# A change to a kernel

A Trainium2 kernel in raw Bass. Each change is traced through the code before it is run; then its result is given, and at the end why.

## The inputs

From the reference program:

~~~python
D_MODEL = 1024
BATCH = 1
SEQ = 512
DEPTH = 1
CHUNK = 64
N_LEFT_CHUNKS = 8
BAND = (N_LEFT_CHUNKS + 1) * CHUNK
A_HEADS = 8
A_HEAD_DIM = 64
A_WIDTH = A_HEADS * A_HEAD_DIM
REL_CLIP = 256
B_HEADS = 8
B_HEAD_DIM = 64
B_WIDTH = B_HEADS * B_HEAD_DIM
IDX_HEADS = 8
IDX_DIM = 32
TOPK_MAX = 256
Q_BLOCK = 128
ROPE_THETA = 500000.0
ROT_DIM_B = B_HEAD_DIM // 4
ROT_DIM_IDX = IDX_DIM // 4
EPS = 1e-6
NEG = -1e30
SPLIT_SIZES = (
    A_WIDTH, A_WIDTH, A_WIDTH, A_WIDTH,
    B_WIDTH, B_HEAD_DIM, B_HEAD_DIM, B_WIDTH,
    IDX_HEADS * IDX_DIM, IDX_DIM, IDX_HEADS,
    D_MODEL, D_MODEL,
)
IN_WIDTH = sum(SPLIT_SIZES)
DEPTH_2 = 2
N_MIXERS = 2
N_A_LAYERS = (DEPTH_2 + 1) // 2
N_B_LAYERS = DEPTH_2 // 2
HG_HEADS = 6
HG_KDIM = 128
HG_VDIM = 128
HG_CHUNK = 64
HG_F = HG_HEADS * HG_KDIM
HG_V = HG_HEADS * HG_VDIM
MLA_HEADS = 6
MLA_Q_LORA = 384
MLA_KV_LORA = 256
MLA_NOPE = 128
MLA_ROPE = 64
MLA_QK = MLA_NOPE + MLA_ROPE
MLA_VDIM = 128
ROPE_THETA_2 = 10000.0
MIX_W = 768
def setup_inputs(seed=0):
    out = dict(first_inputs(seed))
    for name, value in second_inputs(seed + 1).items():
        if name != "x":
            out[name + "_2"] = value
    return out
def setup_inputs(seed=0):
    import zlib
    import numpy as np
    out = dict(_drawn_inputs(seed))
    spreads = {}
    factors = {'norm_gain': 3.452,
     'b_merge': 8.0,
     'rel_bias': 5.569,
     'mix_norm_g_2': 3.402,
     'ffn_norm_g_2': 2.84,
     'mem_norm_g_2': 8.0,
     'mem_q_norm_g_2': 8.0,
     'mem_k_norm_g_2': 8.0,
     'conv_b_2': 2.913,
     'hg_lb_logits_2': 2.902,
     'hg_out_norm_g_2': 4.622,
     'mla_qa_norm_g_2': 8.0,
     'mla_kva_norm_g_2': 8.0,
     'mla_q_norm_g_2': 8.0,
     'mla_k_norm_g_2': 8.0}
    for name, (base, spread) in spreads.items():
        noise = np.random.default_rng([zlib.crc32(name.encode()), seed]).standard_normal(out[name].shape)
        drawn = base * np.exp(spread * noise) if base else spread * noise
        out[name] = __import__('jax').numpy.asarray(drawn.astype(out[name].dtype))
    for name, factor in factors.items():
        out[name] = (out[name] * factor).astype(out[name].dtype)
    return out
~~~

## The kernel

This version passes the check below. Parts that the changes do not touch are left out, as marked.

~~~python
import itertools
from contextlib import ExitStack
import numpy as np
import concourse.bass as bass
from concourse import mybir
F32 = mybir.dt.float32
F32R = mybir.dt.float32r
I32 = mybir.dt.int32
I8 = mybir.dt.int8
ALU = mybir.AluOpType
ACT = mybir.ActivationFunctionType
P = 128
TOK = 512
# ... lines 14 to 22 left out
DH = 64
NHEAD = 8
IDXH = 8
IDXD = 32
# ... lines 27 to 31 left out
RING = 4
SPLIT = 2
SLAB = 1024
# ... lines 35 to 46 left out
        self.slabs, self.banks, self.kts, self.empties = slabs, banks, kts, empties
# ... lines 48 to 50 left out
def plan_stream():
    jobs, emptied, place, before, n, u, at_ = {}, [], [], [], 0, 0, 0
    count = {"act": 0, "dve": 0}
    latest = {}
    def add(name, nslab, nbank, kts, who, among=(0, 1, 2, 3)):
# ... lines 56 to 58 left out
        for _ in range(nbank):
# ... lines 60 to 62 left out
            at_ = at_ % len(among) + 1
# ... lines 64 to 77 left out
    at_ = 0
    for k in range(KD):
        add(f"za{k}", 1, 1, KD, "act", (2, 4))
    at_ = 0
# ... lines 82 to 99 left out
    at_ = 0
# ... lines 101 to 104 left out
    at_ = 0
# ... lines 106 to 129 left out
    at_ = 0
    add("uv1", 1, NT, 2, "act", (4, 3, 0, 1))
    at_ = 0
    ffn(1)
    return jobs, emptied, place, before, n
JOBS, EMPTIED, PLACE, BEFORE, NSLAB = plan_stream()
# ... lines 136 to 156 left out
HEADS, GROUPS = plan_heads()
# ... lines 158 to 174 left out
def build(nc, stream, xt_in, memt_in, pars, convp, consts, rope_tabs, toep, masks8, resets, cz_in, pos_in, out):
    with ExitStack() as ctx:
        BASE = 16512
        KB = 1024
        def at(name, shape, kb, dt=F32):
            return nc.alloc_sbuf_tensor_at(name, shape, dt, offset=BASE + int(kb * KB))
        def bank(name):
            return ctx.enter_context(nc.psum_tensor(name, [P, TOK], F32))
        def sem(name):
            return ctx.enter_context(nc.semaphore(name))
# ... lines 185 to 187 left out
        RAW = at("RAW", [P, RING, SLAB], 48)
        WH = at("WH", [P, SPLIT, SLAB], 64, F32R)
        WL = at("WL", [P, SPLIT, SLAB], 72, F32R)
        CONST = at("CONST", [P, 7, P], 80)
        IDENT, ONES, BONES, ROTB, ROTI, ROTM, CHB = (CONST[:, i, :] for i in range(7))
# ... lines 193 to 201 left out
        TMP = at("TMP", [P, 2, TOK], 110)
        ST = at("ST", [P, 32], 114)
        NR = at("NR", [P, NT, 1], 114.25)
        HR = at("HR", [P, 2, 24, 1], 114.375)
        KS = at("KS", [P, 1, NT], 114.625)
        MX8 = at("MX8", [P, 8], 114.75)
        A0 = 115
        QA = at("QA", [P, 4, TOK], A0 + 0)
# ... lines 210 to 215 left out
        IQ = at("IQ", [P, 2, TOK], A0 + 48)
        IK = at("IK", [P, TOK], A0 + 52)
        COSI = at("COSI", [P, TOK], A0 + 54)
        SINI = at("SINI", [P, TOK], A0 + 56)
        KBT = at("KBT", [P, TOK], A0 + 58)
        COSB = at("COSB", [P, TOK], A0 + 60)
        SINB = at("SINB", [P, TOK], A0 + 62)
        VB = at("VB", [P, NT, DH], A0 + 64)
        IW = at("IW", [P, NT, IDXH], A0 + 65)
# ... lines 225 to 230 stand in the diff
        YBH = at("YBH", [P, 4, TOK], A0 + 24, F32R)
        MH = at("MH", [P, KD, TOK], A0 + 32, F32R)
        ML = at("ML", [P, KD, TOK], A0 + 48, F32R)
# ... lines 234 to 241 left out
        YH = at("YH", [P, KD, TOK], A0 + 0, F32R)
        YL = at("YL", [P, KD, TOK], A0 + 16, F32R)
        HB = at("HB", [P, HG, TOK], A0 + 0)
# ... lines 245 to 249 left out
        MSK = at("MSK", [P, 7 * DH + P], A0 + 72, I8)
        MSKI = at("MSKI", [P, 7 * DH + P], A0 + 76, I32)
# ... lines 252 to 260 left out
        QN = at("QN", [P, MLH, TOK], A0 + 0)
        KN = at("KN", [P, MLH, TOK], A0 + 16)
        QR = at("QR", [P, 3, TOK], A0 + 32)
# ... lines 264 to 268 left out
        ANG = at("ANG", [P, 3, TOK], A0 + 0)
# ... lines 270 to 275 left out
        COSM = at("COSM", [P, TOK], A0 + 80)
        SINM = at("SINM", [P, TOK], A0 + 82)
        POSI = at("POSI", [P, TOK], A0 + 84, I32)
        KPR = at("KPR", [P, TOK], A0 + 60)
        YLM = at("YLM", [P, 2, TOK], A0 + 68, F32R)
        HALF = [slice(0, DH), slice(DH, P)]
        def keys_and_queries(h, m):
            return bass.AP(tensor=HKQ[:, h, :].tensor, offset=TOK * h,
                           ap=[[2 * HG * TOK, P], [2 * m, TOK // (2 * m)], [HG * TOK + m, 2], [1, m]])
        DBS = ctx.enter_context(nc.psum_tensor("DB", [P, 4, TOK], F32))
        SC = [bank(f"SC{i}") for i in range(2)]
# ... lines 287 to 293 stand in the diff
        SUMS_AT = {"mk": (SC[0], 0), "qm0": (SC[0], 16), "hoa": (TB, 16), "hob": (TB, 32), "hoc": (TB, 40),
                   "qm1": (OB, 12), "qn": (SC[0], 28), "kn": (SC[0], 52)}
        KN0 = HEADS["kn0"][1][0]
        def square_at(idx):
# ... lines 298 to 310 left out
        raw_in = [sem(f"raw_in{i}") for i in range(RING)]
        hi_done = sem("hi_done")
        lo_done = sem("lo_done")
# ... lines 314 to 316 left out
        act_emptied = sem("act_emptied")
# ... lines 318 to 351 left out
        vb_turned = sem("vb_turned")
# ... lines 353 to 357 left out
        sum_made = sem("sum_made")
        x_back = sem("x_back")
        squared = sem("squared")
        scaled = sem("scaled")
# ... lines 362 to 367 stand in the diff
        iacc_done = sem("iacc_done")
        qk_done = sem("qk_done")
        bm_done = sem("bm_done")
        exp_done = sem("exp_done")
# ... lines 372 to 403 left out
        dve_chain = sem("dve_chain")
# ... lines 405 to 413 left out
        OUT2 = (OB, DB[3])
        EX = (DB[2], DB[3])
        HOUT = (OB[:, :], OB[:, :], DB[0], SC[0][:, :], SC[1][:, :], OB[:, :])
        MOUT = ((OB, OB), (TB, TB))
# ... lines 418 to 422 left out
        def flipped(s):
            if s["kind"] == "m0":
                return TB[:, :].rearrange("p (e w) -> p e w", e=2), PT[:, 0, :].rearrange("p (e w) -> p e w", e=2)
# ... lines 426 to 450 left out
        def steps_m(l):
            q = QM if l == 0 else QM1
            for p in range(2):
                for i in range(NT):
                    for e in range(2):
                        r = slice(DH * e, DH * e + DH)
                        h = 2 * p + e
                        c = 8 * p + 2 * i + e
                        yield dict(rq=RQM[:, c:c + 1], both=RQM[:, c - e:c - e + 2], qk=[(q[r, p, P * i:P * i + P], MKT[l][r, p, :])], w=MEM,
                                   bias=CZ[:, 0:MEM],
                                   v=[MVT[l][:, s, DH * h:DH * h + DH] for s in range(2)],
                                   bank=MOUT[l][p], o=MOUT[l][p][r, P * i:P * i + P], first=(i == 0 and e == 0), last=(i == NT - 1 and e == 1),
                                   kind=f"m{l}", grp=p)
        def steps_l():
            for j in range(0, MLH, 2):
                for i in range(NT):
                    for e in range(2):
# ... lines 468 to 470 left out
                        yield dict(rq=HR[:, GROUPS["qn"][0] % 2, c, :],
                                   both=HR[:, GROUPS["qn"][0] % 2, c - e:c - e + 2, 0], qk=[(QN[:, h, P * i:P * i + P], KN[:, h, 0:w]),
                                       (QR[r, h // 2, P * i:P * i + P], KR[r, h // 2, 0:w])], w=w,
                                   bias=CZ[:, TOK - w:TOK],
                                   v=[MV[:, s, P * h:P * h + P] for s in range(i + 1)],
                                   bank=OUT2[e], o=OUT2[e][:, P * i:P * i + P], first=(i == 0), last=(i == NT - 1),
# ... lines 477 to 486 left out
        for name, it in (("ab", list(steps_a()) + list(steps_b())), ("m0", list(steps_m(0))),
                         ("lm", list(steps_lm()))):
# ... lines 489 to 506 left out
        def _(sp):
            sp.dma_start(RAW[:, 0, :], stream[0]).then_inc(raw_in[0], 16)
            for k in range(0, KD, 2):
                sp.dma_start(X[:, k, :], xt_in[k]).then_inc(x_in[k], 16)
                if k == 4:
                    sp.dma_start(RAW[:, 1, :], stream[1]).then_inc(raw_in[1], 16)
            sp.dma_start(CONST[:, :, :], consts).then_inc(consts_in, 16)
            for j in range(2, RING):
                sp.dma_start(RAW[:, j, :], stream[j]).then_inc(raw_in[j], 16)
            for i, t in enumerate((COSI, SINI, COSB, SINB)):
# ... lines 517 to 523 stand in the diff
                                 ).then_inc(raw_in[j], 16)
            for n in range(NSLAB // RING * RING, NSLAB):
                sp.wait_ge(lo_done, n - RING + 1)
                sp.dma_start(RAW[:, n % RING, :], stream[n]).then_inc(raw_in[n % RING], 16)
            for m in range(KD):
                sp.wait_ge(dve_emptied, EMPTIED[JOBS[f"dn1{m}"].banks[0]][1])
                sp.dma_start(out[m], X[:, m, :]).then_inc(out_done, 16)
            sp.wait_ge(out_done, 16 * KD)
        @block.gpsimd
        def _(pool):
            def low(j, n):
                s = j % SPLIT
                pool.wait_ge(hi_done, n + 1)
                nc.gpsimd.tensor_tensor(WL[:, s, :], RAW[:, j, :], WH[:, s, :].bitcast(F32),
                                        ALU.subtract).then_inc(lo_done, 1)
            def lows(first, end):
                a, b = -(-first // RING), end // RING
                for n in range(first, a * RING):
                    low(n % RING, n)
                with pool.Fori(a, b) as it:
                    for j in range(RING):
                        low(j, it * RING + j)
                for n in range(b * RING, end):
                    low(n % RING, n)
            def low_in_halves(n):
                a, b = slice(0, SLAB // 2), slice(SLAB // 2, SLAB)
                pool.wait_ge(hi_half, HALVED.index(n) + 1)
                nc.gpsimd.tensor_tensor(WL[:, n % SPLIT, a], RAW[:, n % RING, a], WH[:, n % SPLIT, a].bitcast(F32),
                                        ALU.subtract).then_inc(lo_half, 1)
                pool.wait_ge(hi_done, n + 1)
                nc.gpsimd.tensor_tensor(WL[:, n % SPLIT, b], RAW[:, n % RING, b], WH[:, n % SPLIT, b].bitcast(F32),
                                        ALU.subtract).then_inc(lo_done, 1)
            s0 = JOBS["hg0"].slabs[0]
            nc.gpsimd.memset(QBT[:, :, :], 0.0).then_inc(turn_clear, 1)
# ... lines 558 to 596 left out
        def _(pe):
            mm = nc.tensor.matmul
            def wait_empty(u):
                if BEFORE[u] is not None:
                    who, c = EMPTIED[BEFORE[u]]
                    pe.wait_ge(act_emptied if who == "act" else dve_emptied, c)
# ... lines 603 to 605 left out
            def feature_tiles(name, hi, lo, n=TOK, xready=None, inputs=None):
# ... lines 607 to 610 left out
                for k in range(job.kts):
# ... lines 612 to 615 left out
                    elif k % 8 == 0 or sl in HALVED and k % 8 == 4:
                        pe.wait_ge(lo_done, sl + 1)
# ... lines 618 to 630 left out
            def packed_tiles(name, operands):
# ... lines 632 to 634 left out
                pe.wait_ge(lo_done, sl + 1)
                for a, (hi, lo) in enumerate(operands):
                    wait_empty(job.banks[a])
# ... lines 638 to 650 left out
            def token_tiles(name, hi, lo, n, tiles=NT, xready=None):
                job = JOBS[name]
                per = job.kts // len(job.slabs)
                for j, sl in enumerate(job.slabs):
                    s = sl % SPLIT
                    for kk in range(per):
# ... lines 657 to 659 left out
                        elif kk == (per // 2 if sl in HALVED else 0):
                            pe.wait_ge(lo_done, sl + 1)
                        if xready is not None:
                            pe.wait_ge(xl_done, xready + k + 1)
                        for t in range(tiles):
                            if k == 0:
                                wait_empty(job.banks[t])
# ... lines 667 to 685 left out
            def spread(o, src):
                for t in range(src.shape[-1] // P):
                    last = nc.tensor.transpose(o[:, P * t:P * t + P], src[:, P * t:P * t + P], IDENT)
# ... lines 689 to 695 left out
            def norm_spread(q, n=TOK):
                pe.wait_ge(rs_ready, rooted(q) + 1)
                if q == 3:
                    spread(OB, TMP[:, 0, 0:n]).then_inc(rs_spread, 1)
                else:
                    spread(SC[1], RS[:, 0:n]).then_inc(rs_spread, 1)
            def attention(seg, banks_read, beside=None, pieces=lambda k: 2 * (k >= 2), third=(), turned=()):
# ... lines 703 to 705 left out
                for k in range(n + 3):
                    if k < n:
# ... lines 708 to 714 left out
                        for a in range(len(pair[0]["qk"])):
                            for s in pair:
                                if s["kind"] == "m1" and s is pair[1]:
                                    pe.wait_ge(qk_done, s["g"])
                                last = mm(s["score"][:, 0:s["w"]], *s["qk"][a], start=(a == 0), stop=(a == len(s["qk"]) - 1))
# ... lines 720 to 723 left out
                    if k >= 3:
                        pair = seg[k - 3]
                        pe.wait_ge(pt_done, pair[0]["g"] // 2 + 1)
                        if pair[0]["first"] and pair[1]["left"]:
# ... lines 728 to 730 left out
                        for t in range(nv):
                            for e, s in enumerate(pair):
                                last = mm(s["o"], s["v"][t], pt[:, e, P * t:P * t + P], start=(t == 0), stop=(t == nv - 1))
                        last.then_inc(pv_done, 1)
                    if 2 <= k < n + 2:
# ... lines 736 to 742 left out
                            pe.wait_ge(nrm_done, s["g"] + 1)
                            for t in range(s["w"] // P):
                                last = nc.tensor.transpose(tb[:, e, P * t:P * t + P], PROB[s["g"] % 4][:, P * t:P * t + P], IDENT)
# ... lines 746 to 754 stand in the diff
                q0, names, m, nt = GROUPS[group]
                bank_, c0 = SUMS_AT[group]
                idxs = HEADS[names[a]][1]
                c = c0 + m * nt * a
                o, idx = bank_[:, c:c + m * nt], idxs[part]
                mat = BONES[:, 0:P:DH] if m == 2 else ONES[:, 0:1]
                sq = (TMP[:, int(names[a][2]) % 2, :] if group[:2] == "ho" else square_at(idx))[:, 0:P * nt]
                pe.wait_ge(hs_sq, idx + 1)
                if group == "qn":
                    o = bank_[:, c0 + 8 * (a // 2) + (a % 2) * (part == 0):c0 + 8 * (a // 2) + 8]
                    mat = BONES[:, 0:P:DH] if part else mat
                    sum_cols(o, sq, mat, part == 1 and a == 0, part == 0 and a == MLH - 1, 2).then_inc(hs_ss, 1)
                else:
                    sum_cols(o, sq, mat, part == 0, part == len(idxs) - 1).then_inc(hs_ss, 1)
            def head_spread(name, bank_=None):
# ... lines 770 to 775 left out
                src = HB[:, int(name[2]), :] if group[:2] == "ho" else RH[q % 2]
                if group == "mk":
                    c = slice(MEM * (q % 2), MEM * (q % 2) + MEM)
                    bank_, src = (SC[1], OB)[q // 2][:, c], RH[q // 2][:, c]
                spread(bank_ if bank_ is not None else (SC[1], OB)[q % 2], src[:, 0:n]).then_inc(hs_rb, 1)
            pe.wait_ge(zeros_set, 1)
            for _ in range(5):
                mm(OB[:, :], PT[:, 0, 0:P], PT[:, 0, :], start=True, stop=True)
            feature_job("vbiw", xh, xl, xready=0)
            feature_job("iq0", xh, xl)
            pe.wait_ge(consts_in, 16)
            for k, _ in enumerate(feature_tiles("iq1", xh, xl)):
                if k == 4:
                    norm_sum(0)
                    pe.wait_ge(*emptied("vbiw"))
                    for t in range(NT):
                        last = nc.tensor.transpose(TB[:, 128 * t:128 * t + 72], SQ[0:72, 1, P * t:P * t + P],
                                                   IDENT[0:72, 0:72])
# ... lines 794 to 809 stand in the diff
                        pe.wait_ge(irelu_done, n)
                    for h in range(4):
                        r = slice(IDXD * h, IDXD * h + IDXD)
                        mm(LOGIT[h][:, 0:P * (i + 1)], IQ[r, four, P * i:P * i + P], IK[r, 0:P * (i + 1)],
# ... lines 814 to 821 left out
            pe.wait_ge(*emptied("ka3", dve_emptied))
            pe.wait_ge(*emptied("va"))
            gates = itertools.chain(*(feature_tiles(k, xh, xl) for k in [f"za{k}" for k in range(KD)] + ["zb0"]))
            attention(segments["ab"], [], gates, lambda k: 2 if k < 32 else 1, turned=[emptied("gb3"), (roped, 8)])
# ... lines 826 to 859 left out
            feature_job("qm00", xh, xl, inputs=lambda j: emptied(f"o1_{j}", dve_emptied))
# ... lines 861 to 916 left out
            first, second = (feature_tiles(f"wo0{k}", lambda j: YH[:, WO0[j], :],
                                           lambda j: YL[:, YLSLOT[WO0[j]], :] if WO0[j] < HG else YLM[:, WO0[j] - HG, :],
                                           inputs=output_ready) for k in range(2))
            def output_spread(a):
                pe.wait_ge(*((ho_out, 4), (ho_out, 5), emptied("hg4", dve_emptied), (lv_cp, 59), (lv_cp, 60), (ho_out, 6))[a])
# ... lines 922 to 927 left out
            for h in range(HG):
                tiles = GATE_AT.get(h, [1, 2, 3, 4, 5, 7, 7, 8])
                for l in range(10):
                    if l:
                        level(h, l)
                    if h and l == 6:
                        if h == 1:
                            pe.wait_ge(*emptied("hg0", dve_emptied))
# ... lines 936 to 969 left out
            def tail(l, hi, lo, ni, inputs, jobs=range(KD)):
# ... lines 971 to 982 left out
                with pe.Fori(1, FF // 2) as it:
                    for j in range(4):
                        pe.wait_ge(dve_emptied, it * 4 + (d0 + j))
                        pe.wait_ge(lo_done, it * 4 + (s0 + j + 1))
# ... lines 987 to 997 left out
                with pe.Fori(0, KD // 4) as it:
                    for j in range(4):
                        pe.wait_ge(dve_emptied, it * 4 + (d0 + j))
                        o = DB[j][:, :]
                        for k in range(FF):
                            sl = s0 + 3 * j + k // 8
                            s, c = sl % SPLIT, slice(P * (k % 8), P * (k % 8) + P)
                            if k % 8 == 0:
                                pe.wait_ge(lo_done, it * 12 + (sl + 1))
# ... lines 1007 to 1021 left out
            sum_cols(OB[:, 4:8], SQ[:, 0, :], ONES[:, 0:1]).then_inc(lat_ss, 1)
# ... lines 1023 to 1035 left out
            pe.wait_ge(*emptied("ckv1", dve_emptied))
            packed_job("ukn0", [ckv] * 4)
            pe.wait_ge(lat_acc, 2)
            sum_cols(OB[:, 8:12], PB[:, 0, :], ONES[:, 0:1]).then_inc(lat_ss, 1)
# ... lines 1040 to 1045 left out
            pe.wait_ge(*emptied("cq2", dve_emptied))
# ... lines 1047 to 1077 left out
            pe.wait_ge(roped, 12)
# ... lines 1079 to 1091 left out
        def _(act):
            A = nc.scalar.activation
            split_next = [0]
            def high(n, turn=0, turns=0):
                if n >= SPLIT:
                    act.wait_ge(slab_used, turn * turns + (n - SPLIT + 1))
                act.wait_ge(raw_in[n % RING], turn * (16 * turns // RING) + 16 * (n // RING + 1))
                if n in HALVED:
                    A(WH[:, n % SPLIT, 0:SLAB // 2], RAW[:, n % RING, 0:SLAB // 2], ACT.Copy).then_inc(hi_half, 1)
                    A(WH[:, n % SPLIT, SLAB // 2:], RAW[:, n % RING, SLAB // 2:], ACT.Copy).then_inc(hi_done, 1)
                else:
                    A(WH[:, n % SPLIT, :], RAW[:, n % RING, :], ACT.Copy).then_inc(hi_done, 1)
# ... lines 1104 to 1114 left out
            def evac(name, dst, func=ACT.Copy, t=0, width=TOK, **kw):
                job_ready(name)
                A(dst, DB[JOBS[name].bank(t)][:, 0:width], func, **kw).then_inc(act_emptied, 1)
            def norm_squares(ni, src, ready, n=TOK, tiles=range(KD)):
                for k in tiles:
# ... lines 1120 to 1122 left out
                    A(SQ[:, k % 2, 0:n] if k else PB[:, 0, 0:n], src(k), ACT.Square).then_inc(sq_done, 1)
# ... lines 1124 to 1132 left out
            def late_tile(k, dk, b, gain, final=None):
# ... lines 1134 to 1140 left out
                A(flat(X[:, dk, :]), DB[b][:, :], ACT.Copy).then_inc(x_back, 1)
            def head_square(idx, src, n=TOK):
# ... lines 1143 to 1148 left out
                A(square_at(idx)[:, 0:n], src, ACT.Square).then_inc(hs_sq, 1)
# ... lines 1150 to 1158 left out
            def attention(seg, after=None, ending=None, outputs=False):
                n = len(seg)
                def high_out(pair):
                    for s in pair:
                        if s["last"]:
                            act.wait_ge(pv_done, s["g"] // 2 + 1)
                            A(YH1[:, s["grp"] + 6 * (s["kind"] == "m1"), :], s["bank"][:, :], ACT.Copy).then_inc(o_high, 1)
                for k in range(n + 1):
# ... lines 1167 to 1178 left out
                    if k >= 1:
# ... lines 1180 to 1184 left out
                        A(pt, tb, ACT.Copy).then_inc(pt_done, 1)
# ... lines 1186 to 1206 left out
            A(SQ[0:72, 1, :], DB[JOBS["vbiw"].bank()][0:72, :], ACT.Copy).then_inc(act_emptied, 1)
            norm_std(0)
            evac("iq0", IQ[:, 0, :])
            act.wait_ge(lb_e, 1)
            A(LBC[:, 0:18], LBC[:, 0:18], ACT.Exp).then_inc(lb_e, 1)
            act.wait_ge(vb_turned, 1)
            turned = TB[:, :].rearrange("p (t n) -> p t n", n=P)
            act.wait_ge(col_ready, 1)
            for t in range(NT):
                A(IW[:, t, :], turned[:, t, DH:DH + IDXH], ACT.Identity, scale=ST[:, 20 + t:21 + t])
                last = A(VB[:, t, :], turned[:, t, 0:DH], ACT.Identity, scale=NR[:, t, :])
            last.then_inc(vb_turned, 1)
            evac("iq1", IQ[:, 1, :])
# ... lines 1220 to 1226 stand in the diff
            split_past("qa0")
            split_past("qa1")
            n = 0
# ... lines 1230 to 1241 left out
            act.wait_ge(roped, 4)
# ... lines 1243 to 1248 left out
            for t in range(NT):
                A(VA[:, t, :], DB[JOBS["va"].bank(t)][:, :], ACT.Identity, scale=NR[:, t, :]).then_inc(act_emptied, 1)
                if t == 0:
                    split_past("va")
            for k in range(4):
                evac(f"qb{k}", QB[:, k, :], scale=DH ** -0.5)
            act.wait_ge(turn_clear, 1)
            act.wait_ge(act_emptied, EMPTIED[JOBS["qb3"].banks[0]][1])
            for h in range(P // DH):
                for to, at_ in ((DH * h, DH * h + 8), (DH * h + 8, DH * h)):
                    act.dma_start(QBT[to:to + 8, :, :], QB[at_:at_ + 8, :, :]).then_inc(qb_turned, 16)
# ... lines 1260 to 1267 left out
            def next_bias(s):
                done, at_ = divmod(s["g"] // 2 - 5, 4)
                if s is segments["ab"][s["g"] // 2][0] and at_ == 0 and done >= 0:
# ... lines 1271 to 1275 left out
            act.wait_ge(act_emptied, EMPTIED[JOBS["za7"].banks[0]][1])
# ... lines 1277 to 1303 left out
            def memory_values(l):
                job_ready(f"mv{l}")
                for t in range(2):
                    A(MVT[l][:, t, :], DB[JOBS[f"mv{l}"].bank(t)][:, 0:MEM], ACT.Identity, scale=ST[:, 28 + t:29 + t]
                      ).then_inc(act_emptied, 1)
            def memory_squares(l):
                for k in range(2):
                    act.wait_ge(dve_emptied, EMPTIED[JOBS[f"mk{l}{k}"].banks[0]][1])
# ... lines 1312 to 1326 left out
            act.wait_ge(act_emptied, EMPTIED[JOBS["qm01"].banks[0]][1])
            for k in range(2):
                head_square(HEADS[f"qm0{k}"][1][0], QM[:, k, :])
            for k in range(HG):
# ... lines 1331 to 1337 left out
                A(HK[:, k, :], b[:, :], ACT.Sigmoid, scale=-1.0).then_inc(act_emptied, 1)
            for k in range(HG):
                act.wait_ge(act_emptied, EMPTIED[JOBS[f"hf{k}"].banks[0]][1])
                A(HB[:, k, :], HB[:, k, :], ACT.Ln, scale=LBC[:, 30 + k:31 + k], bias=LBC[:, 24 + k:25 + k]).then_inc(hf_ln, 1)
            for k in range(HG):
                split_past(f"hq{k}")
                act.wait_ge(rscaled, HG + k + 1)
                A(HQ[:, k, :], DB[JOBS[f"hq{k}"].bank()], ACT.Silu).then_inc(act_emptied, 1)
            def values(k, tiles=range(NT)):
                for t in tiles:
                    A(HV[:, t, 384 * k:384 * k + 384], DB[JOBS[f"hv{k}"].bank(t)][:, 0:384], ACT.Identity,
                      scale=ST[:, 24 + t:25 + t]).then_inc(act_emptied, 1)
# ... lines 1350 to 1368 left out
            act.wait_ge(act_emptied, EMPTIED[JOBS["hv1"].banks[1]][1])
# ... lines 1370 to 1372 left out
            def head_out(h):
                act.wait_ge(ho_mm, h + 1)
                A(HQ[:, h, :], OB[:, :], ACT.Copy).then_inc(ho_out, 1)
# ... lines 1376 to 1378 left out
            def square(use, src):
                if use >= 2:
                    act.wait_ge(hs_ss, HEADS[f"ho{use - 2}"][1][0] + 1)
                A(TMP[:, use % 2, :], src, ACT.Square).then_inc(hs_sq, 1)
            def output_high(h, bank_):
                act.wait_ge(out_made, h + 1)
                A(YH[:, h, :], bank_, ACT.Copy).then_inc(yh_made, 1)
# ... lines 1386 to 1423 left out
            def tail(l, ni):
# ... lines 1425 to 1430 left out
                with act.Fori(0, FF // 2) as it:
                    for jj in range(2):
# ... lines 1433 to 1441 left out
                        act.wait_ge(dve_emptied, it * 4 + (EMPTIED[u0 + 2 * jj][1]))
# ... lines 1443 to 1458 left out
            def evacuated(name, t=0):
                act.wait_ge(act_emptied, EMPTIED[JOBS[name].banks[t]][1])
# ... lines 1461 to 1491 left out
            def key_factors(*heads):
                for h in heads:
                    q = spread_of(f"kn{h}")
                    act.wait_ge(hs_rb, q - 1)
                    A(RH[q % 2].rearrange("p (t n) -> p t n", n=P) if q % 2 else RS[:, :].rearrange("p (t n) -> p t n", n=P),
                      HR[:, GROUPS["kn"][0] % 2, NT * h:NT * h + NT, :].broadcast_to([P, NT, P]), ACT.Copy).then_inc(hs_bc, 1)
            for k in range(3):
# ... lines 1499 to 1501 left out
                A(QR[:, k, :], b[:, :], ACT.Identity, scale=col("qn", 1)).then_inc(act_emptied, 1)
# ... lines 1503 to 1519 left out
            def head_values(k):
                act.wait_ge(slab_used, JOBS[f"uv{k}"].done)
                for t in range(NT):
                    A(MV[:, t, 384 * k:384 * k + 384], DB[JOBS[f"uv{k}"].bank(t)][:, 0:384], ACT.Identity,
                      scale=VSCALE[:, t:t + 1]).then_inc(act_emptied, 1)
# ... lines 1525 to 1537 left out
        def _(dve):
# ... lines 1539 to 1560 left out
            def first_out(name, dst, scale=1.0):
                dve.wait_ge(slab_used, JOBS[name].done)
                V.scalar_tensor_tensor(dst, DB[JOBS[name].bank()], scale, ROOT0[:, :], ALU.mult, ALU.mult).then_inc(dve_emptied, 1)
            def split_out(hi, lo, src, signal=None):
# ... lines 1565 to 1568 left out
                else:
                    last.then_inc(signal, 1)
            def rope(r, x, cos, sin, turned, ready):
                dve.wait_ge(*ready)
                if r:
                    dve.wait_ge(roped, r)
                link(V.tensor_tensor(TMP[:, 0, :], turned, sin, ALU.mult))
                link(V.tensor_tensor(x, x, cos, ALU.mult))
                V.tensor_tensor(x, x, TMP[:, 0, :], ALU.add).then_inc(roped, 1)
# ... lines 1578 to 1603 left out
            def group_out(s):
                dve.wait_ge(pv_done, s["g"] // 2 + 1)
                p, src = s["grp"], s["bank"][:, :]
                if s["kind"] in "ab":
# ... lines 1608 to 1610 left out
                    src = TMP[:, 0, :]
# ... lines 1612 to 1614 left out
                else:
                    t = p + 6 * (s["kind"] == "m1")
                    dve.wait_ge(o_high, LATENT_OUT[t] - 10)
                    V.tensor_tensor(YL1[:, t, :], src, YH1[:, t, :].bitcast(F32), ALU.subtract).then_inc(o_out, 1)
                    return
                link(V.tensor_copy(hi[:, t, :], src))
                yield
                low = YLM[:, p, :] if s["kind"] == "m0" else lo[:, t, :]
                V.tensor_tensor(low, src, hi[:, t, :].bitcast(F32), ALU.subtract).then_inc(o_out, 1)
                if src is not s["bank"]:
                    dve.wait_ge(o_out, s["group"] + 1)
            def attention(seg, beside=None, keep=False, between=None):
# ... lines 1627 to 1636 left out
                for k in range(n + 4):
# ... lines 1638 to 1641 left out
                    if k < n:
                        for s in seg[k]:
                            g = s["g"]
                            if s["kind"] == "a" and s["first"]:
# ... lines 1646 to 1653 left out
                        if "rq" in s:
                            dve.wait_ge(score_read, s["g"] + 1 - SCALED0)
                            least = ST[:, s["g"] % 4 - 1:s["g"] % 4 + 1]
                            V.scalar_tensor_tensor(least, least, -1.0, s["both"], ALU.mult, ALU.mult).then_inc(bm_done, 2)
# ... lines 1658 to 1668 left out
                for group in () if keep else leaving:
                    for _ in group:
                        pass
                dve.wait_ge(tr_done, seg[-1][0]["g"] // 2 + 1)
# ... lines 1673 to 1678 stand in the diff
                dve.wait_ge(xh_done, k + 1)
                V.scalar_tensor_tensor(XL[:, k, :], X[:, k, :], col("norm_gain", k), XH[:, k, :].bitcast(F32), ALU.mult,
                                       ALU.subtract).then_inc(xl_done, 1)
            for k in range(1, KD):
# ... lines 1683 to 1694 left out
            V.tensor_scalar(ST[:, 20:24], NR[:, :, 0], float(IDXH ** -0.5 * IDXD ** -0.5), None, ALU.mult).then_inc(col_ready, 1)
# ... lines 1696 to 1703 left out
            for l in range(2):
                link(V.tensor_tensor(GAINM[l], col(f"mq{l}"), col(f"mk{l}"), ALU.mult))
            link(V.tensor_tensor(GAIN2, PAR[:, c1:c1 + KD], PAR[:, c2:c2 + KD], ALU.mult))
            V.tensor_scalar(mx, om, float(P ** -0.5), None, ALU.mult).then_inc(lb_done, 1)
# ... lines 1708 to 1720 stand in the diff
                w = P * (i + 1)
                sc = MB[:, off:off + w]
                for h in range(IDXH):
                    dve.wait_ge(irelu_done, n + 1)
# ... lines 1725 to 1731 left out
                    if n in (4, 8):
                        first_out(f"qa{n // 4 + 1}", QA[:, n // 4 + 1, :], DH ** -0.5)
                    elif n % 4 == 0:
                        first_out(f"ka{n // 4 - 3}", KA[:, n // 4 - 3, :])
# ... lines 1736 to 1752 left out
            for k in range(8):
                first_scaled(SCALED[k])
                if 2 <= k < 6:
                    rope(2 + k, QB[:, k - 2, :], COSB[:, :], SINB[:, :], QBT[:, k - 2, :], (qb_turned, 16 * 4))
# ... lines 1757 to 1763 left out
            for k in range(KD):
# ... lines 1765 to 1769 left out
                dve.wait_ge(act_emptied, EMPTIED[JOBS[f"zb{k}"].banks[0]][1])
                V.tensor_tensor(TMP[:, 1, :], DB[j.bank(1)][:, :], SQ[:, k % 2, :], ALU.mult).then_inc(dve_emptied, 1)
                dve.wait_ge(dve_emptied, EMPTIED[j.banks[1]][1])
# ... lines 1773 to 1777 left out
            link(V.memset(TB[:, :], 0.0))
            link(V.memset(OB[:, :], 0.0))
# ... lines 1780 to 1800 left out
            V.tensor_copy(PB[:, 2, :], TB[:, :]).then_inc(acc_done, 1)
            V.tensor_copy(TMP[:, 1, :], OB[:, :]).then_inc(acc_done, 1)
# ... lines 1803 to 1816 left out
            for src, dst in ((24, RS), (20, TMP[:, 0, :])):
                V.tensor_copy(dst[:, 0:TOK].rearrange("p (t n) -> p t n", n=P),
                              ST[:, src:src + 4].rearrange("p (t o) -> p t o", o=1).broadcast_to([P, NT, P])).then_inc(rs_ready, 1)
# ... lines 1820 to 1878 left out
            def output_made(h, bank_):
                dve.wait_ge(hs_rb, spread_of(f"ho{h}") + 1)
                link(V.scalar_tensor_tensor(bank_, HQ[:, h, :], LBC[:, 0:1], bank_, ALU.mult, ALU.mult))
                dve.wait_ge(dve_emptied, EMPTIED[JOBS[f"hg{h}"].banks[0]][1])
                V.tensor_tensor(bank_, bank_, HGT[:, h, :], ALU.mult).then_inc(out_made, 1)
            def output_gated(h):
                dve.wait_ge(hs_sq, HEADS[f"ho{h}"][1][0] + 1)
                dve.wait_ge(dve_emptied, EMPTIED[JOBS[f"hg{h}"].banks[0]][1])
# ... lines 1887 to 1912 left out
            def place(h, l):
# ... lines 1914 to 1922 left out
                if l < 7:
                    m = LEVELS[l]
                    V.copy_predicated(PT[:, h % 2, :].rearrange("p (t n s m) -> p t n s m", t=NT, s=2, m=m)[:, :, :, 1, :],
                                      MSK[:, DH * l:DH * l + DH].rearrange("p (t n m) -> p t n m", t=1, m=m
                                                                           ).broadcast_to([P, NT, DH // m, m]),
                                      s[:, 0:DH * NT].rearrange("p (t n m) -> p t n m", t=NT, m=m)).then_inc(lv_cp, 1)
# ... lines 1929 to 1985 left out
            def tail(l, ni, gain):
# ... lines 1987 to 2030 left out
                with dve.Fori(0, KD // 4) as it:
# ... lines 2032 to 2046 left out
            def angle(i):
                dst, quarter = ANG[:, 2 * i, :], 0.25 * i
                link(V.tensor_scalar(turns, ang, float(1 / (2 * np.pi)), quarter, ALU.mult, ALU.add))
                link(V.tensor_scalar(turns, turns, ROUND, ROUND, ALU.add, ALU.subtract))
                link(V.scalar_tensor_tensor(dst, turns, -TURN[0], ang, ALU.mult, ALU.add))
                link(V.scalar_tensor_tensor(dst, turns, -TURN[1], dst, ALU.mult, ALU.add))
                link(V.scalar_tensor_tensor(dst, turns, -TURN[2], dst, ALU.mult, ALU.add))
                link(V.tensor_scalar(dst, dst, float(2 * np.pi * quarter), HALFTURN, ALU.add, ALU.min))
                V.tensor_scalar(dst, dst, -HALFTURN, None, ALU.max).then_inc(ang_done, 1)
# ... lines 2056 to 2058 left out
            link(V.tensor_scalar(EPSM, VAR, DH * EPS, None, ALU.mult))
# ... lines 2060 to 2070 left out
            V.tensor_scalar(KPR[:, :], DB[JOBS["kpe"].bank()], col("kn", 1), None, ALU.mult).then_inc(dve_emptied, 1)
            dve.wait_ge(lat_ss, 1)
            link(V.scalar_tensor_tensor(VKV2[:, 0:4], OB[:, 4:8], 1.0 / 256, EPSV, ALU.mult, ALU.add))
# ... lines 2074 to 2088 left out
            link(V.scalar_tensor_tensor(EPSQ, OB[:, 8:12], 1.0 / 384, EPSV, ALU.mult, ALU.add))
            link(V.tensor_scalar(EPSQ, EPSQ, 192 * EPS, None, ALU.mult))
            dve.wait_ge(kv_spread, 1)
            dve.wait_ge(dve_emptied, EMPTIED[JOBS["kpe"].banks[0]][1])
# ... lines 2093 to 2099 stand in the diff
            V.tensor_tensor(kn.rearrange("p (h t) -> p h t", t=NT), SC[0][:, c:c + 24].rearrange("p (h t) -> p h t", t=NT),
                            KS[:, :, :].broadcast_to([P, MLH, NT]), ALU.add).then_inc(kn_sum, 1)
# ... lines 2102 to 2116 stand in the diff
            qn, c = HR[:, GROUPS["qn"][0] % 2, 0:24, 0], SUMS_AT["qn"][1]
            V.tensor_tensor(qn.rearrange("p (k t e) -> p k t e", k=3, e=2),
                            SC[0][:, c:c + 24].rearrange("p (k t e) -> p k t e", k=3, e=2),
                            EPSQ.rearrange("p (k t e) -> p k t e", k=1, e=1).broadcast_to([P, 3, NT, 2]), ALU.add
# ... lines 2121 to 2126 left out
def host_layout(inputs):
# ... lines 2128 to 2132 left out
    stream = np.zeros((NSLAB, P, SLAB), np.float32)
    def tiles(w):
        return w.reshape(-1, P, w.shape[1]).transpose(1, 0, 2)
    def feature(name, w):
        t = tiles(w)
        for a, n in enumerate(JOBS[name].slabs):
            part = t[:, 8 * a:8 * a + 8, :]
            stream[n, :, :part.shape[1] * P] = part.reshape(P, -1)
    def packed(name, ws):
        stream[JOBS[name].slabs[0], :, :P * JOBS[name].kts * len(ws)] = np.concatenate(
            [tiles(w) for w in ws], 1).reshape(P, -1)
    def token(name, w):
        t, slabs = tiles(w), JOBS[name].slabs
        per = t.shape[1] // len(slabs)
        for a, n in enumerate(slabs):
            part = t[:, per * a:per * a + per, :]
            stream[n, :, :per * w.shape[1]] = part.reshape(P, -1)
    def c(w, k):
        return w[:, P * k:P * k + P]
    feature("vbiw", np.concatenate([vb, iw, np.zeros((D, P - DH - IDXH), np.float32)], 1))
    feature("iq0", c(iq, 0))
    feature("iq1", c(iq, 1))
    feature("ikb", np.concatenate([kb, ik, np.zeros((D, P - DH - IDXD), np.float32)], 1))
# ... lines 2156 to 2220 left out
        for half in range(2):
# ... lines 2222 to 2224 left out
    def rotation(head, rot, sign):
        m, half = np.zeros((P, P), np.float32), rot // 2
# ... lines 2227 to 2236 left out
    def rope_table(head, rot):
        half = rot // 2
# ... lines 2239 to 2248 left out
    at_ = 256 + np.minimum(part - c_ + TOK - P, 256)
# ... lines 2250 to 2258 left out
    return dict(stream=stream, xt=xt, memt=memt, pars=pars, convp=convp, consts=consts, rope=rope_tabs,
                toep=toep, masks8=masks8, resets=resets, cz=cz, pos=f["positions_2"][0].astype(np.int32))
# ... lines 2261 to 2274 left out
~~~

## The check

Each version is built for the chip and then run in the instruction-level simulator with its race detector on. The run must end, and the outputs must be finite and agree with the reference within bounds. A version can fail by a data race, a semaphore race, a deadlock, NaN or inf, wrong values, a read of memory that it has not written, or a refusal by the build. The simulator fills memory that was never written with NaN and refuses most reads of bytes that still belong to an earlier tile.

## Change 1, to the kernel above

~~~diff
--- before.py
+++ after.py
@@ -225,6 +225,9 @@
         MB = at("MB", [P, 1152], A0 + 66)
         ZA = at("ZA", [P, KD, TOK], A0 + 71)
         QBT = at("QBT", [P, 4, TOK], A0 + 71)
+        IQT = at("IQT", [P, 2, TOK], A0 + 79)
+        IKT = at("IKT", [P, TOK], A0 + 83)
+        KBTT = at("KBTT", [P, TOK], A0 + 85)
         YAH = at("YAH", [P, 4, TOK], A0 + 0, F32R)
         YAL = at("YAL", [P, 4, TOK], A0 + 8, F32R)
         YBL = at("YBL", [P, 4, TOK], A0 + 16, F32R)
@@ -287,7 +290,6 @@
         TB = bank("TB")
         OB = bank("OB")
         DB = [DBS[:, i, :] for i in range(4)] + [TB[:, :]]
-        RB = [TB, OB]
         RH = [RS, SB[:, 1, :]]
         LOGIT = (SC[0], SC[1], TB, OB)
         RELU = (SB[:, 0, :], SB[:, 1, :], PB[:, 0, :], PB[:, 1, :])
@@ -362,6 +364,10 @@
         rot_done = sem("rot_done")
         turn_clear = sem("turn_clear")
         qb_turned = sem("qb_turned")
+        iq_turned = sem("iq_turned")
+        ik_turned = sem("ik_turned")
+        kb_turned = sem("kb_turned")
+        ik_first = sem("ik_first")
         roped = sem("roped")
         ilog_done = sem("ilog_done")
         irelu_done = sem("irelu_done")
@@ -517,7 +523,23 @@
                 sp.dma_start(t[:, :], rope_tabs[i]).then_inc(tabs_in, 16)
             sp.dma_start(CZ[:, :], cz_in).then_inc(tabs_in, 16)
             sp.dma_start(CW[:, :, :, :], convp).then_inc(tabs_in, 16)
-            with sp.Fori(1, NSLAB // RING) as it:
+            def turn_halves(dst, src, at_, head, half, signal):
+                for h in range(P // head):
+                    a = at_(h)
+                    sp.dma_start(dst[head * h:head * h + half], src[a + half:a + 2 * half]).then_inc(signal, 16)
+                    sp.dma_start(dst[head * h + half:head * h + 2 * half], src[a:a + half]).then_inc(signal, 16)
+            for n in range(RING, 4 * RING):
+                if n == 7:
+                    sp.wait_ge(turn_clear, 2)
+                    sp.wait_ge(act_emptied, EMPTIED[JOBS["iq1"].banks[0]][1])
+                    turn_halves(IQT, IQ, lambda h: IDXD * h, IDXD, 4, iq_turned)
+                    sp.wait_ge(ik_first, 1)
+                    turn_halves(IKT, IK, lambda h: 0, IDXD, 4, ik_turned)
+                    sp.wait_ge(act_emptied, EMPTIED[JOBS["ikb"].banks[0]][1])
+                    turn_halves(KBTT, KBT, lambda h: 0, DH, 8, kb_turned)
+                sp.wait_ge(lo_done, n - RING + 1)
+                sp.dma_start(RAW[:, n % RING, :], stream[n]).then_inc(raw_in[n % RING], 16)
+            with sp.Fori(4, NSLAB // RING) as it:
                 for j in range(RING):
                     sp.wait_ge(lo_done, it * RING + (j - RING + 1))
                     sp.dma_start(RAW[:, j, :], stream[bass.ds(it * RING + j, 1)].rearrange("o p n -> (o p) n")
@@ -746,9 +768,8 @@
                         last.then_inc(tr_done, 1)
             def rotate(r, mat, src, ready):
                 pe.wait_ge(*ready)
-                if r >= 2:
-                    pe.wait_ge(roped, r - 1 if r < 8 else r)
-                mm(RB[r % 2 if r < 8 else 0][:, :], mat, src, start=True, stop=True).then_inc(rot_done, 1)
+                pe.wait_ge(roped, r)
+                mm(TB[:, :], mat, src, start=True, stop=True).then_inc(rot_done, 1)
             def emptied(name, by=act_emptied):
                 return by, EMPTIED[JOBS[name].banks[-1]][1]
             def head_sum(group, a, part=0):
@@ -794,16 +815,12 @@
                     last.then_inc(vb_turned, 1)
             norm_spread(0)
             feature_job("ikb", xh, xl)
-            pe.wait_ge(vb_turned, 2)
-            rotate(0, ROTI, IQ[:, 0, :], emptied("iq0"))
-            rotate(1, ROTI, IQ[:, 1, :], emptied("iq1"))
             feature_job("qa0", xh, xl)
-            rotate(2, ROTI, IK[:, :], emptied("ikb"))
-            rotate(3, ROTB, KBT[:, :], emptied("ikb"))
             feature_job("qa1", xh, xl)
             n = 0
             fill = ["qa2", "qa3", "ka0", "ka1", "ka2", "ka3"]
-            pe.wait_ge(roped, 4)
+            pe.wait_ge(vb_turned, 2)
+            pe.wait_ge(roped, 3)
             for i in range(1, NT):
                 for four in range(IDXH // 4):
                     if n:
@@ -1220,7 +1237,9 @@
             job_ready("ikb")
             both = DB[JOBS["ikb"].bank()]
             for a in range(P // IDXD):
-                A(IK[IDXD * a:IDXD * a + IDXD, :], both[DH:DH + IDXD, :], ACT.Copy)
+                first = A(IK[IDXD * a:IDXD * a + IDXD, :], both[DH:DH + IDXD, :], ACT.Copy)
+                if a == 0:
+                    first.then_inc(ik_first, 1)
             for half in HALF:
                 last = A(KBT[half, :], both[0:DH, :], ACT.Copy)
             last.then_inc(act_emptied, 1)
@@ -1673,6 +1692,9 @@
                 return itertools.chain(*leaving)
             V.memset(ST[:, 31:32], 1.0).then_inc(one_set, 1)
             V.memset(PT[:, 0, :], 0.0).then_inc(zeros_set, 1)
+            V.memset(IQT[:, :, :], 0.0)
+            V.memset(IKT[:, :], 0.0)
+            V.memset(KBTT[:, :], 0.0).then_inc(turn_clear, 1)
             dve.wait_ge(pars_in, 16)
             for k in range(KD):
                 dve.wait_ge(x_in[k], 16)
@@ -1708,13 +1730,13 @@
             dve.wait_ge(tabs_in, 16 * 6)
             for table in (COSI, SINI):
                 link(V.tensor_tensor(table[:, :], table[:, :], ROOT0[:, :], ALU.mult))
-            rope(0, IQ[:, 0, :], COSI[:, :], SINI[:, :], TB[:, :], (rot_done, 1))
-            rope(1, IQ[:, 1, :], COSI[:, :], SINI[:, :], OB[:, :], (rot_done, 2))
+            rope(0, IQ[:, 0, :], COSI[:, :], SINI[:, :], IQT[:, 0, :], (iq_turned, 16 * 8))
+            rope(1, IQ[:, 1, :], COSI[:, :], SINI[:, :], IQT[:, 1, :], (iq_turned, 16 * 8))
+            first_out("qa0", QA[:, 0, :], DH ** -0.5)
+            rope(2, IK[:, :], COSI[:, :], SINI[:, :], IKT[:, :], (ik_turned, 16 * 8))
             for table in (COSB, SINB):
                 link(V.tensor_tensor(table[:, :], table[:, :], ROOT0[:, :], ALU.mult))
-            first_out("qa0", QA[:, 0, :], DH ** -0.5)
-            rope(2, IK[:, :], COSI[:, :], SINI[:, :], TB[:, :], (rot_done, 3))
-            rope(3, KBT[:, :], COSB[:, :], SINB[:, :], OB[:, :], (rot_done, 4))
+            rope(3, KBT[:, :], COSB[:, :], SINB[:, :], KBTT[:, :], (kb_turned, 16 * 4))
             first_out("qa1", QA[:, 1, :], DH ** -0.5)
             n, off = 0, 0
             for i in range(1, NT):
@@ -2093,7 +2115,7 @@
             V.tensor_tensor(KPR[:, :], KPR[:, :], SC[1][:, :], ALU.mult).then_inc(gain_done, 1)
             dve.wait_ge(sin_done, 2)
             dve.wait_ge(gain_done, 1)
-            rope(8, KPR[:, :], COSM[:, :], SINM[:, :], TB[:, :], (rot_done, 5))
+            rope(8, KPR[:, :], COSM[:, :], SINM[:, :], TB[:, :], (rot_done, 1))
             dve.wait_ge(roped, 9)
             dve.wait_ge(hs_ss, HEADS["kn5"][1][0] + 1)
             kn, c = HR[:, GROUPS["kn"][0] % 2, 0:24, 0], SUMS_AT["kn"][1]
@@ -2102,15 +2124,15 @@
             query_sums("qm1")
             dve.wait_ge(kn_std, 1)
             V.reciprocal(kn, kn).then_inc(kn_root, 1)
-            rope(9, QR[:, 0, :], COSM[:, :], SINM[:, :], TB[:, :], (rot_done, 6))
+            rope(9, QR[:, 0, :], COSM[:, :], SINM[:, :], TB[:, :], (rot_done, 2))
             def keys(*heads):
                 for h in heads:
                     r, half = head_root(f"kn{h}"), HALF[h % 2]
                     link(V.scalar_tensor_tensor(KN[:, h, :], KN[:, h, :], GAINQK, r, ALU.mult, ALU.mult))
                     V.tensor_tensor(KR[half, h // 2, :], KPR[half, :], r[half], ALU.mult).then_inc(hs_done, 1)
-            rope(10, QR[:, 1, :], COSM[:, :], SINM[:, :], TB[:, :], (rot_done, 7))
+            rope(10, QR[:, 1, :], COSM[:, :], SINM[:, :], TB[:, :], (rot_done, 3))
             keys(0, 1)
-            rope(11, QR[:, 2, :], COSM[:, :], SINM[:, :], TB[:, :], (rot_done, 8))
+            rope(11, QR[:, 2, :], COSM[:, :], SINM[:, :], TB[:, :], (rot_done, 4))
             keys(2, 3, 4, 5)
             query_roots("qm1")
             dve.wait_ge(hs_ss, max(HEADS[f"qn{h}"][1][0] for h in range(MLH)) + 1)
~~~

### Trace

1. Inventory, in the diff's order.
 - SBUF: IQT (A0+79, 4 KB), IKT (A0+83, 2 KB) and KBTT (A0+85, 2 KB) are added. `RB` is removed.
 - Semaphores: iq_turned, ik_turned, kb_turned and ik_first are added.
 - SP: slabs 4 to 15 are unrolled. Before slab 7 come 8 + 8 + 4 row-swapping DMAs. The Fori now starts at 4.
 - PE: `rotate` always waits `roped >= r` and writes TB. Rotates 0 to 3 go, the vb_turned wait moves down, and roped 4 becomes 3.
 - ACT: the first of the four IK copies raises ik_first.
 - DVE: three memsets, the last raising turn_clear. Ropes 0 to 3 read the new buffers. rot_done 5..8 becomes 1..4.

2. Space and aliasing. The end is 16512 + (115+87)*1024 = 223360 bytes, below 229376. IQT, IKT and KBTT lie in ZA's range, A0+71 to A0+87. QBT ends at A0+79 and MSKI near A0+78.25, so neither touches them. ZA is filled from the za jobs, after ACT's printed `act.wait_ge(roped, 4)`. By then ropes 0 to 3 have read all three buffers.

3. turn_clear now has two incrementers, Pool's QBT memset and DVE's KBTT memset. Can ACT's `act.wait_ge(turn_clear, 1)` be met by DVE's increment alone? ACT passes `roped, 4` first. Rope 0 needs iq_turned 128, which comes from DMAs that SP issues after `sp.wait_ge(turn_clear, 2)`. So both increments precede ACT's wait through that chain. SP's own wait needs both. The three DVE memsets share one increment on the last, and the Trainium skill's PSUM page calls the VectorE queue strict FIFO.

4. DMA counts. For head 32, h = 0..3 with two DMAs each gives 8 * 16 = 128, matching `16 * 8`. For KBTT, h = 0, 1 gives 4 * 16 = 64, matching `16 * 4`. IQT rows 0..3 come from IQ rows 4..7, rows 4..7 from 0..3, and the last block fills rows 96..103. IKT takes IK rows 0..7 for every h, which is right because the four blocks are copies. Halves 4 and 8 match rotary widths 8 and 16. Other rows are zero from the memsets.

5. Could SP's block before slab 7 deadlock? Slabs 4, 5 and 6 are already issued, waiting on lo_done 1, 2 and 3. The first jobs fill one 1024-wide slab each: vbiw 0, iq0 1, iq1 2, ikb 3. Emptying ikb needs slab 3. With SPLIT = 2, high(7) needs slab_used 6, which lies past ikb. No cycle appears. At n = 15 the wait is lo_done 12, and the Fori starts at slab 16 with lo_done 13, so the stream continues without a gap.

6. PE. The logits write SC[0], SC[1], TB and OB. TB's transposed vbiw is protected by `vb_turned, 2`, still ahead of them. The jobs between use the plan's default banks 0 to 3, not TB. `roped, 3` covers IQ 0, IQ 1 and IK. KBT is not read by the logits, and attention's printed `(roped, 8)` covers it. The surviving rotates 8 to 11 raise rot_done to 1..4, equal to the new waits, because the four early increments are gone.

7. Signs. The swap DMAs carry no sign. QB already uses a plain swap with SINB while KBT used ROTB with the same SINB, so SINB must carry the sign. The construction of SINI and ROTI is left out. The shared `rope_table(head, rot)` is consistent with SINI being signed too.

8. Ropes 0 and 1. SP waits for iq1's act_emptied, which is after iq0's. DVE waits for all eight swaps before writing IQ in place. ACT's writes, the DMA reads and DVE's writes are ordered.

9. Rope 3. SP waits for ikb's act_emptied, raised by the last KBT copy, before the KBTT DMAs. DVE waits kb_turned 64. That chain covers both KBT halves and, in ACT's order, all four IK copies.

10. Rope 2. IK is written by four ACT instructions: partitions 0..31, 32..63, 64..95 and 96..127. Only a = 0 raises ik_first. SP waits `ik_first, 1` and issues the IKT DMAs, which read only IK rows 0..7. DVE then runs `rope(2, IK[:, :], ..., (ik_turned, 16 * 8))`, whose `V.tensor_tensor(x, x, cos, ALU.mult)` reads and writes all 128 partitions. What orders ACT's copies a = 1, 2, 3 before it? ik_turned 128 follows only copy 0. `roped, 2` is DVE's own. The old route, PE's `rotate(2, ..., emptied("ikb"))`, which waited for the whole evacuation, is removed.

11. Does `first_out("qa0")`, placed before rope 2, supply the order? It waits slab_used for qa0, slab 4. PE needs hi_done for slab 4, and high(4) needs only slab_used 3, before ikb is used. qa0's default bank differs from ikb's, its predecessor in the rotation, so wait_empty does not name ikb's evacuation. ACT's exact place for high(4) is in the left-out body of split_past. The two-deep split permits it before the ikb evacuation, and `split_past("qa0")` printed after that evacuation suits slabs beyond qa0. SP's wait for ikb's act_emptied comes after the IKT DMAs and feeds kb_turned, which DVE first waits for in rope 3, and the loads from slab 7 on, which qa0 (slab 4) does not need.

12. Size of the gap. The swap DMAs take about 2 µs each to complete by the Trainium skill's DMA page, so the three remaining ACT copies would usually have landed. The values would then be right, but elapsed time is not an order, and a race detector compares orders.

13. Weighing. The turn_clear reuse, aliasing, counts and SP stall close. The open place is IK partitions 32..127: ACT writes them, and DVE's rope 2 reads and overwrites them behind a semaphore tied only to partitions 0..31. A reported data race on IK is the likeliest first failure. The remaining doubt is the unprinted splitting order, which could tie qa0 to the ikb evacuation.

Verdict before the run: it fails with a data race (chance of passing: 32 in 100).

### Result

The version failed with a data race.

~~~text
RaceCondition: Single-core race (core 0)
READ(IK_79) without proper synchronization with prior op WRITE(IK_79) which is Activation instruction #44, but this READ is only synchronized with Activation instructions through #43.
Prior Instruction I-7160 : ACT Activation out=[dt.float32@IK_79_set+16384:[[512, 32], [1, 512]]] in=[dt.float32@DB_set+132608:[[2048, 32], [1, 512]], 0, 1, 0] func=ActivationFunctionType.Copy 
Current Instruction I-9464 : DVE TensorTensor wait:S[dve_chain]>=22 out=[dt.float32@IK_79_set:[[512, 128], [1, 512]]] in=[dt.float32@IK_79_set:[[512, 128], [1, 512]], dt.float32@COSI_80_set:[[512, 128], [1, 512]]] op=AluOpType.mult  update:S[dve_chain]++1
~~~

## Trying a fix

Step 10 holds: DVE I-9464 is rope 2's cosine product, ordered only through Activation #43, the `ik_first` copy; I-7160 (#44) is the next. DVE must wait for `ikb`'s evacuation, keeping the early IKT swap. ACT's `turn_clear` count is also raised to its two incrementers: 2.

~~~diff
--- before.py
+++ after.py
@@ -1272,5 +1272,5 @@
             for k in range(4):
                 evac(f"qb{k}", QB[:, k, :], scale=DH ** -0.5)
-            act.wait_ge(turn_clear, 1)
+            act.wait_ge(turn_clear, 2)
             act.wait_ge(act_emptied, EMPTIED[JOBS["qb3"].banks[0]][1])
             for h in range(P // DH):
@@ -1734,4 +1734,5 @@
             rope(1, IQ[:, 1, :], COSI[:, :], SINI[:, :], IQT[:, 1, :], (iq_turned, 16 * 8))
             first_out("qa0", QA[:, 0, :], DH ** -0.5)
+            dve.wait_ge(act_emptied, EMPTIED[JOBS["ikb"].banks[0]][1])
             rope(2, IK[:, :], COSI[:, :], SINI[:, :], IKT[:, :], (ik_turned, 16 * 8))
             for table in (COSB, SINB):
~~~

The evacuation increment comes from ACT's last KBT copy, later in its queue than all four IK copies, so rope 2 follows every writer. That evacuation needs nothing from rope 2, and rope 3 already depends on it through `kb_turned`, so no cycle arises. Both `turn_clear` increments precede ACT's wait, so a count of 2 ends. The remaining risk is a second fault hidden behind this one, in the left-out readers of the new buffers' range or in the table signs. Chance of passing: 82 in 100.

The patched version passed the check.

The run confirms that the wait for `ikb`'s evacuation cures the fault; the patched version was not run on a chip. It adds more order than needed: rope 2 now also waits for both KBT copies, which it does not touch, so it may no longer overlap them. The change of ACT's `turn_clear` count to 2 was not tested alone: by step 3 both increments already preceded that wait.

## Why change 1 failed

The deciding rule comes from the code and the message: a semaphore raised by a compute instruction covers that instruction and the compute that precedes it in its queue, never later copies.

In the passing kernel, `rotate(2, ROTI, IK[:, :], emptied("ikb"))` waited for the increment after all IK and KBT copies, and rope 2 waited for that rotation through `rot_done`.

On a chip nothing holds DVE back either. The Trainium skill's architecture page calls unsynchronized access to the same memory a real hazard, though the delay of the DMAs would likely often hide it. That is not run.

The trace in hindsight. Step 10 decided it, by setting what `ik_turned` covers against the partitions that the rope touches. The result settles the doubt of step 11, which rested on the left-out body of `split_past` and on a reading of where high(4) is issued: waiting for qa0 did not cover the later IK copies. Step 7 also rested on left-out lines, the building of SINI and ROTI; the patched version keeps the same plain swaps and passes, so the signs hold. Step 12's timing is an estimate that no run shows.

To carry over. When a transfer may start after the first of several writes to a buffer, check whether each later read or write of the buffer is ordered after all the writes whose bytes it touches, or only after that transfer.
